# A change to a kernel

A Trainium2 kernel in Tile for eight cores. Each change is traced through the code before it is run; then its result is given, and at the end why.

## The inputs

From the reference program:

~~~python
D_MODEL = 1024
BATCH = 1
SEQ = 2048
DEPTH = 1
GRID_W = 64
CTX_LEN = 256
D_MIX = D_MODEL
D_ATTN = D_MIX // 2
D_POOL = D_MIX - D_ATTN
MLA_HEADS = 4
QK_NOPE_DIM = 128
QK_ROPE_DIM = 64
QK_HEAD_DIM = QK_NOPE_DIM + QK_ROPE_DIM
V_HEAD_DIM = D_ATTN // MLA_HEADS
Q_LORA_RANK = 256
KV_LORA_RANK = 128
ROPE_AXIS_DIM = QK_ROPE_DIM // 2
ROPE_BASE = 10000.0
POOL_WINDOWS = (2, 4, 8, 16)
POOL_GROUPS = len(POOL_WINDOWS)
POOL_GROUP_DIM = D_POOL // POOL_GROUPS
Q_BLOCK = 128
NORM_EPS = 1e-6
OFF_CQ = 0
OFF_CKV = OFF_CQ + Q_LORA_RANK
OFF_KR = OFF_CKV + KV_LORA_RANK
OFF_GA = OFF_KR + QK_ROPE_DIM
OFF_PIN = OFF_GA + D_ATTN
OFF_GP = OFF_PIN + D_POOL
D_IN_PROJ = OFF_GP + D_POOL
kernel_name = "hymba_mla_pool_adaln_prefix"
_drawn_inputs = setup_float32
def setup_float32(seed: int = 0) -> dict:
    key = jax.random.key(0)
    ks = jax.random.split(key, 20)
    f32 = jnp.float32
    nrm = lambda k, shape, s: jax.random.normal(k, shape, f32) * s
    return {
        "x": nrm(ks[0], (BATCH, SEQ, D_MODEL), 1.0),
        "c": nrm(ks[1], (BATCH, D_MODEL), 1.0),
        "ctx": nrm(ks[2], (BATCH, CTX_LEN, D_MODEL), 1.0),
        "c_ctx": nrm(ks[3], (D_MODEL,), 1.0),
        "w_mod": nrm(ks[4], (DEPTH, D_MODEL, 3 * D_MODEL), 0.5 * D_MODEL ** -0.5),
        "b_mod": nrm(ks[5], (DEPTH, 3 * D_MODEL), 0.02),
        "norm_g": 1.0 + nrm(ks[6], (DEPTH, D_MODEL), 0.1),
        "w_in": nrm(ks[7], (DEPTH, D_MODEL, D_IN_PROJ), D_MODEL ** -0.5),
        "q_lora_g": 1.0 + nrm(ks[8], (DEPTH, Q_LORA_RANK), 0.1),
        "w_uq": nrm(ks[9], (DEPTH, Q_LORA_RANK, MLA_HEADS * QK_HEAD_DIM), Q_LORA_RANK ** -0.5),
        "kv_lora_g": 1.0 + nrm(ks[10], (DEPTH, KV_LORA_RANK), 0.1),
        "w_ukv": nrm(ks[11], (DEPTH, KV_LORA_RANK, MLA_HEADS * (QK_NOPE_DIM + V_HEAD_DIM)), KV_LORA_RANK ** -0.5),
        "q_norm_g": 1.0 + nrm(ks[12], (DEPTH, QK_HEAD_DIM), 0.1),
        "k_norm_g": 1.0 + nrm(ks[13], (DEPTH, QK_HEAD_DIM), 0.1),
        "w_pool": nrm(ks[14], (DEPTH, POOL_GROUPS, POOL_GROUP_DIM, POOL_GROUP_DIM), POOL_GROUP_DIM ** -0.5),
        "pool_scale": 1.0 + nrm(ks[15], (DEPTH, D_POOL), 0.1),
        "w_out": nrm(ks[16], (DEPTH, D_MIX, D_MODEL), D_MIX ** -0.5),
    }
def setup_float32(seed=0):
    import zlib
    import numpy as np
    out = dict(_drawn_inputs(seed))
    spreads = {}
    factors = {'ctx': 8.0,
     'c_ctx': 8.0,
     'b_mod': 5.518,
     'norm_g': 2.944,
     'q_lora_g': 8.0,
     'w_uq': 4.885,
     'kv_lora_g': 8.0,
     'q_norm_g': 8.0,
     'k_norm_g': 8.0,
     'pool_scale': 4.402}
    for name, (base, spread) in spreads.items():
        noise = np.random.default_rng([zlib.crc32(name.encode()), seed]).standard_normal(out[name].shape)
        drawn = base * np.exp(spread * noise) if base else spread * noise
        out[name] = __import__('jax').numpy.asarray(drawn.astype(out[name].dtype))
    for name, factor in factors.items():
        out[name] = (out[name] * factor).astype(out[name].dtype)
    return out
def setup_inputs():
    return {k: jnp.asarray(v).astype(jnp.bfloat16) for k, v in setup_float32(0).items()}
~~~

## The kernel

This version passes the check below. Parts that the changes do not touch are left out, as marked.

~~~python
import contextlib
import numpy as np
import concourse.bass as bass
from concourse import mybir
from concourse.libnrt import (
    PhysicalAddress,
    get_dma_mask_from_physical,
    logical_to_physical_core_id,
)
AF = mybir.ActivationFunctionType
ALU = mybir.AluOpType
F32 = mybir.dt.float32
F16 = mybir.dt.float16
BF16 = mybir.dt.bfloat16
AX = mybir.AxisListType
# ... lines 16 to 22 left out
EPS = 1e-6
SCALE = 192.0 ** -0.5
# ... lines 25 to 36 left out
def _rope_table():
# ... lines 38 to 41 left out
    ang = np.concatenate([ar, ar, ac, ac], axis=-1)
    sign = np.concatenate([-np.ones(16), np.ones(16)] * 2).astype(np.float32)
    cs = np.concatenate([np.cos(ang), np.sin(ang) * sign], axis=-1).astype(np.float32)
# ... lines 45 to 59 left out
def _edge_table():
    tab = np.ones((8, 64), np.float32)
    t = np.arange(2048)
    for g, w in enumerate((2, 4, 8, 16)):
# ... lines 64 to 69 left out
def _route(arm, rank):
    phys = logical_to_physical_core_id(arm.logical - arm.logical % 8 + rank, arm.node_id_4)
    pa = PhysicalAddress.from_phys(phys, node_id=arm.node_id_4)
    return pa.pnc, pa.rid, get_dma_mask_from_physical(arm.pa.phys, phys)
def _bcast(ap, axis, n):
    a = ap.unsqueeze(axis)
    shape = list(a.shape)
    shape[axis] = n
    return a.broadcast_to(shape)
def kernel(tc, ins, outs):
    nc = tc.nc
    out = outs[0][0]
    x_d, ctx_d = ins["x"][0], ins["ctx"][0]
    w_in_d = ins["w_in"][0].rearrange("(k p) n -> p k n", p=128)
    w_out_d = ins["w_out"][0].rearrange("(k p) n -> p k n", p=128)
    w_mod_d = ins["w_mod"][0].rearrange("(p k) n -> p k n", p=128)
    const_d = nc.inline_tensor(_const_table(), name="const_tab")
# ... lines 87 to 92 stand in the diff
        sm = top.enter_context(tc.sbuf_pool(name="small", bufs=4))
        mg = cst.tile([128, 8, 6], F32, name="mg")
        kn_g = cst.tile([128, 8, 256], F16, name="kn_g")
        kr_g = cst.tile([128, 8, 256], F16, name="kr_g")
        kx_g = cst.tile([128, 8, 2, 32], F16, name="kx_g")
        q_g = cst.tile([128, 8, 2, 128], F16, name="q_g")
        v_g = cst.tile([128, 16, 129], F16, name="v_g")
# ... lines 100 to 113 stand in the diff
        def P1(name, dt=F32):
            return pp.tile([128, 512 if dt == F32 else 1024], dt, tag="p1", bufs=8, name=name)
        ccv = pro.tile([128, 2, 8], BF16, name="ccv")
        wmod = pro.tile([128, 8, 384], BF16, name="wmod")
        xt = cst.tile([128, 2, 1024], BF16, name="xt")
        con = cst.tile([128, 3, 128], F16, name="con")
        xe = pro.tile([32, 1024], BF16, name="xe")
        bm = pro.tile([1, 384], BF16, name="bm")
        NV = 19
        vec = pro.tile([NV, 128], BF16, name="vec")
        V_NG, V_QL, V_KL, V_PS, V_QN, V_KN, V_QR, V_KR = 0, 8, 10, 11, 15, 16, 17, 18
        wlat = pro.tile([128, 8, 448], BF16, name="wlat")
        wukv = pro.tile([128, 1024], BF16, name="wukv")
        wuq = pro.tile([128, 2, 768], BF16, name="wuq")
        rope = pro.tile([128, 288], F32, name="rope")
        edge = cst.tile([128, 64], F32, name="edge")
        wgate = cst.tile([128, 3, 8, 512], BF16, name="wgate")
        wpool = cst.tile([128, 4, 128], BF16, name="wpool")
        wout = cst.tile([128, 8, 1024], BF16, name="wout")
        def vrow(eng, at, n, src):
            eng.dma_start(out=vec[at : at + n, :], in_=src.rearrange("o (n f) -> (o n) f", f=128))
# ... lines 135 to 141 stand in the diff
        nc.sync.dma_start(out=con[:], in_=const_d[:, :, :])
        nc.gpsimd.dma_start(out=bm[:], in_=ins["b_mod"][0:1, :])
        vrow(nc.gpsimd, V_NG, 8, ins["norm_g"][0:1, :])
        vrow(nc.gpsimd, V_QL, 2, ins["q_lora_g"][0:1, :])
        vrow(nc.gpsimd, V_KL, 1, ins["kv_lora_g"][0:1, :])
        vrow(nc.gpsimd, V_PS, 4, ins["pool_scale"][0:1, :])
        for n_at, r_at, nm_ in ((V_QN, V_QR, "q_norm_g"), (V_KN, V_KR, "k_norm_g")):
            vrow(nc.gpsimd, n_at, 1, ins[nm_][0:1, 0:128])
            nc.sync.dma_start(
                out=vec[r_at : r_at + 1, :].rearrange("p (s d) -> p s d", s=2),
                in_=ins[nm_][0:1, 128:192].unsqueeze(1).broadcast_to([1, 2, 64]),
            )
        ident, jsum, psw = con[:, 0, :], con[:, 1, :], con[:, 2, :]
        ones = cst.tile([128, 512], BF16, name="ones")
# ... lines 156 to 159 left out
        epsc = cst.tile([128, 2], F32, name="epsc")
        nc.vector.memset(epsc[:, 0:1], EPS)
        nc.vector.memset(epsc[:, 1:2], EPS * EPS)
        sqkv = pro.tile([128, 384], BF16, name="sqkv")
        nc.vector.memset(sqkv[:, 288:384], 1.0)
        def warm(n):
# ... lines 166 to 184 stand in the diff
        nc.vector.reciprocal(ec[:], ec[:])
        sc = pro.tile([128, 8, 2], F16, name="sc")
# ... lines 187 to 192 stand in the diff
                nc.tensor.matmul(
                    pm[:, 2 * j : 2 * j + 2], lhsT=wmod[:, k, 128 * j : 128 * j + 128], rhs=sc[:, k, :], start=(k == 0), stop=False
                )
            nc.tensor.matmul(
                pm[:, 2 * j : 2 * j + 2], lhsT=bm[:, 128 * j : 128 * j + 128], rhs=ones[0:1, 0:2], start=False, stop=True
# ... lines 198 to 235 stand in the diff
        nc.tensor.transpose(pv[:, 0:NV], vec[:], identb[:])
        cols = cst.tile([128, NV], F32, name="cols")
        nc.vector.tensor_copy(cols[:], pv[:, 0:NV])
        amul = pro.tile([128, 8, 2], F32, name="amul")
# ... lines 240 to 273 stand in the diff
                    lhsT=wlat[:, k, 128 * j : 128 * j + 128],
                    rhs=hT[:, k, 0:256],
# ... lines 276 to 329 stand in the diff
        for g in range(2):
            nc.tensor.matmul(
                ssk[g][:], lhsT=one, rhs=sqk[:, 2 * g : 2 * g + 2, :].rearrange("p h c -> p (h c)"), start=True, stop=True
# ... lines 333 to 341 stand in the diff
        kx_s = pro.tile([128, 4, 2, 2, 32], F16, name="kx_s")
        krm = pro.tile([128, 288], F32, name="krm")
        groups = [
            (slice(0, 2), slice(0, 256), ssk[0][:]),
            (slice(2, 4), slice(0, 256), ssk[1][:]),
            (slice(0, 4), slice(256, 288), sskc),
        ]
        for i, (hs, csl, ss) in enumerate(groups):
            nh = hs.stop - hs.start
            dst = ak[:, hs, csl]
            nc.vector.scalar_tensor_tensor(
                dst, ss.rearrange("p (h c) -> p h c", h=nh), 1.0 / 192, _bcast(zz[:, csl], 1, nh), op0=ALU.mult, op1=ALU.add
# ... lines 354 to 366 stand in the diff
                lst[g] = P1("q")
                for h in (2 * g, 2 * g + 1):
                    o = 256 * (h % 2)
                    for j in range(2):
                        nc.tensor.matmul(
                            lst[g][:, o : o + 256], lhsT=wsel(j, h), rhs=latq[:, j, :], start=(j == 0), stop=(j == 1)
                        )
                nc.scalar.activation(dst[:, 2 * g : 2 * g + 2, :].rearrange("p h c -> p (h c)"), lst[g][:], AF.Square)
        for g in range(2):
            hs = slice(2 * g, 2 * g + 2)
# ... lines 377 to 384 stand in the diff
        nc.vector.tensor_copy(kx_s[:, :, 1], kx_s[:, :, 0])
        n = 0
        for dst, src in (
            (kn_g[:], kn_s[:].rearrange("p h t c -> p (h t) c")),
            (kr_g[:], kr_s[:].rearrange("p h t c -> p (h t) c")),
            (kx_g[:].rearrange("p r z c -> p r (z c)"), kx_s[:].rearrange("p h t z c -> p (h t) (z c)")),
        ):
            n += cc.remote_dma_broadcast_einops(dst, src, remote_sem=s_k, rearrange="R p S c -> S p R c")
# ... lines 393 to 399 stand in the diff
        qsv = q_s[:].rearrange("p (h t) z (m e) -> p h t z m e", t=2, e=2)
        for g in range(2):
            ssq[g] = P1("ssq")
            hs = slice(2 * g, 2 * g + 2)
            for j in range(2):
                nc.tensor.matmul(ssq[g][:], lhsT=one, rhs=_bcast(sqq[:, j, :], 1, 2), start=(j == 0), stop=False)
            nc.tensor.matmul(ssq[g][:], lhsT=one, rhs=sqn[:, hs, :].rearrange("p h c -> p (h c)"), start=False, stop=False)
            nc.tensor.matmul(ssq[g][:], lhsT=half[:], rhs=sqr[:, hs, :].rearrange("p h c -> p (h c)"), start=False, stop=True)
            av = aq[:, hs, :].rearrange("p h c -> p (h c)")
            nc.scalar.activation(av, ssq[g][:], AF.Ln, scale=1.0 / 192, bias=epsc[:, 1:2])
            nc.scalar.activation(av, av, AF.Exp, scale=-0.5)
            nc.gpsimd.tensor_tensor(csa[:, hs, :], aq[:, hs, :], _bcast(csq[:], 1, 2), op=ALU.mult)
        def perm(ap, t):
            return ap.rearrange("p (h m t e) -> p h m t e", h=2, t=2, e=2)[:, :, :, t, :]
        for g in range(2):
            hs = slice(2 * g, 2 * g + 2)
            av = aq[:, hs, :].rearrange("p h c -> p (h c)")
            cv = csa[:, hs, :].rearrange("p h c -> p (h c)")
            for t in range(2):
                nc.vector.scalar_tensor_tensor(
                    qsv[:, hs, t, 0], perm(qn[g][:], t), gqk[:], perm(av, t), op0=ALU.mult, op1=ALU.mult
                )
            for t in range(2):
                nc.vector.tensor_tensor(qsv[:, hs, t, 1], perm(qr[g][:], t), perm(cv, t), op=ALU.mult)
# ... lines 424 to 433 left out
        nc.vector.memset(vc_s[:, :, :, 128:129], 1.0)
        rv = pro.tile([128, 3], F32, name="rv")
# ... lines 436 to 442 stand in the diff
            nc.tensor.matmul(pvv[:n_, :], lhsT=latkv[:, 128 * t : 128 * t + n_], rhs=wv, start=True, stop=True)
            src = pvv[:n_, :].rearrange("p (h d) -> p h d", h=4)
            d0, d1 = (v_s[:, :, 0, t, 0:128], v_s[:, :, 1, t, 0:128]) if t < 2 else (vc_s[:, :, 0, 0:128], vc_s[:, :, 1, 0:128])
            nc.scalar.activation(d0, src, AF.Copy, scale=rv[:n_, t : t + 1])
# ... lines 447 to 458 left out
        pin = cst.tile([128, 4, 272], F16, name="pin")
        pe_s = cst.tile([128, 4, 16], F16, name="pe_s")
        def feat(j, f, dst):
            for k in range(8):
                nc.tensor.matmul(
                    dst, lhsT=wgate[:, j, k, 128 * f : 128 * f + 128], rhs=hT[:, k, 0:256], start=(k == 0), stop=(k == 7)
                )
        for f2 in range(2):
            ph = P1("ph")
            for f in range(2):
                feat(1, 2 * f2 + f, ph[:, 256 * f : 256 * f + 256])
            nc.scalar.copy(pin[:, 2 * f2 : 2 * f2 + 2, 8:264], ph[:].rearrange("p (f c) -> p f c", f=2))
# ... lines 471 to 479 left out
        nc.sync.dma_start(out=pin[:, :, 0:8], in_=pev[:, bass.ds(pid, 1), :, 8:16].rearrange("p o f c -> p (o f) c"))
        nc.sync.dma_start(out=pin[:, :, 264:272], in_=pev[:, bass.ds(pid + 2, 1), :, 0:8].rearrange("p o f c -> p (o f) c"))
        for w in (wgate[0:1, 0, 0, 0:1], wpool[0:1, 0, 0:1], wout[0:1, 0, 0:1], wout[0:1, 4, 0:1]):
            nc.gpsimd.tensor_copy(w, v_g[0:1, 0, 0:1])
        nc.sync.dma_start(out=wpool[:], in_=ins["w_pool"][0].rearrange("g c d -> c g d"))
        bulk_gate(0)
        nc.sync.dma_start(out=wout[:, 0:4, :], in_=w_out_d[:, 0:4, :])
        nc.sync.dma_start(out=wout[:, 4:8, :], in_=w_out_d[:, 4:8, :])
        grow = cst.tile([128, 1024], F32, name="grow")
        gcol = pro.tile([128, 8], F16, name="gcol")
        nc.vector.tensor_copy(gcol[:], mod[:, 16:24, 0])
        for hf in range(2):
            pgr = P1("pgr")
            for k in range(4):
                nc.tensor.matmul(
                    pgr[:, 128 * k : 128 * k + 128],
                    lhsT=gcol[:, 4 * hf + k : 4 * hf + k + 1].broadcast_to([128, 128]),
                    rhs=ident,
                    start=True,
                    stop=True,
                )
# ... lines 501 to 511 stand in the diff
        def spread(a):
            for z in range(2):
# ... lines 514 to 517 left out
                        for i in range(2):
                            nc.gpsimd.tensor_copy(q1v[:, z, i, b], qgv[:, z, b, 1, :, :, 2 * i : 2 * i + 2])
# ... lines 520 to 526 stand in the diff
            if pc == 0:
                return q_u[0][:, z, 2 * jj : 2 * jj + 2, :].rearrange("p r c -> p (r c)")
            return q_u[1][:, z, pc - 1, 4 * jj : 4 * jj + 4, :].rearrange("p r c -> p (r c)")
        sS, nmt, pS, tS, pTS, poS = {}, {}, {}, {}, {}, {}
        def qk(g):
            ti, u = divmod(g, 3)
            pc, jj = TILES[ti]
            if u == 0:
                nmt[ti] = sm.tile([128, 3], F32, name="nmt")
            s = sS[g] = pa_.tile([128, 1024], F32, tag="s", bufs=2, name="s")
            for c0, cn in ((0, 512), (512, 256)):
                k0 = 768 * u + c0
                for z, kf in ((0, knf), (1, krf)):
                    rhs = kf[:, k0 : k0 + cn] if k0 < 2048 else kx_g[:, :, z, :]
                    nc.tensor.matmul(s[:, c0 : c0 + cn], lhsT=qtile(pc, jj, z), rhs=rhs, start=(z == 0), stop=(z == 1))
# ... lines 542 to 552 stand in the diff
            for j in range(6):
                nc.tensor.transpose(tp[:, 128 * j : 128 * j + 128], p[:, 128 * j : 128 * j + 128], ident)
            pT = pTS[g] = wk.tile([128, 768], F16, name="pT")
# ... lines 556 to 559 left out
        def pv_mm(g):
            ti, u = divmod(g, 3)
            if u == 0:
                poS[ti] = pa_.tile([128, 512], F32, tag="o", bufs=2, name="po")
            pT = pTS.pop(g)
            for j in range(6):
                kt = 6 * u + j
                rhs = v_g[:, kt, :] if kt < 16 else vx_g[:, kt - 16, :]
                nc.tensor.matmul(
                    poS[ti][:, 129 * u : 129 * u + 129], lhsT=pT[:, 128 * j : 128 * j + 128], rhs=rhs, start=(j == 0), stop=(j == 5)
                )
        onS = {}
        def combine(ti):
            po = poS.pop(ti)
            pov = po[:, 0:387].rearrange("p (u d) -> p u d", u=3)
            nm = nmt.pop(ti)
            nmin = sm.tile([128, 1], F32, name="nmin")
            nc.vector.tensor_reduce(nmin[:], nm[:], axis=AX.X, op=ALU.min)
            w = sm.tile([128, 3], F32, name="w")
            nc.scalar.activation(w[:], nm[:], AF.Exp, scale=-1.0, bias=nmin[:])
            lw = sm.tile([128, 3], F32, name="lw")
            nc.vector.tensor_tensor(lw[:], pov[:, :, 128], w[:], op=ALU.mult)
            rt = sm.tile([128, 1], F32, name="rt")
            nc.vector.tensor_reduce(rt[:], lw[:], axis=AX.X, op=ALU.add)
            nc.vector.reciprocal(rt[:], rt[:])
            nc.vector.tensor_scalar(w[:], w[:], rt[:], None, op0=ALU.mult)
# ... lines 586 to 609 stand in the diff
                for k in range(8):
                    ff = 2 * f2 + f
                    nc.tensor.matmul(
                        pg[:, 256 * f : 256 * f + 256],
                        lhsT=wgate[:, j, k, 128 * ff : 128 * ff + 128],
                        rhs=hT[:, k, 0:256],
                        start=(k == 0),
                        stop=(k == 7),
# ... lines 618 to 633 stand in the diff
                cur, width, step = pin[:, g, :], 272, 1
                while step < w:
                    width -= step
                    nx = wk.tile([128, 272], F32, name="win")
                    nc.gpsimd.tensor_tensor(nx[:, 0:width], cur[:, 0:width], cur[:, step : step + width], op=ALU.add)
# ... lines 639 to 641 left out
                for e0, c0 in ((0, 0), (8, 248)):
                    sl = slice(o + c0, o + c0 + 8)
                    nc.gpsimd.tensor_tensor(cur[:, sl], cur[:, sl], edge[:, e0 + 16 * g : e0 + 16 * g + 8], op=ALU.mult)
                nc.gpsimd.tensor_scalar(cur[:, o : o + 256], cur[:, o : o + 256], 1.0 / w, None, op0=ALU.mult)
                nc.gpsimd.tensor_tensor(pooled[:, g, :], cur[:, o : o + 256], pin[:, g, 8:264], op=ALU.subtract)
        def fold(ks):
# ... lines 648 to 653 stand in the diff
                    nc.tensor.matmul(
                        py[:, 256 * g : 256 * g + 256], lhsT=wpool[:, 2 * g2 + g, :], rhs=pooled[:, 2 * g2 + g, :], start=True, stop=True
                    )
                for g in range(2):
                    gg = 2 * g2 + g
                    nc.vector.scalar_tensor_tensor(
                        brp[:, gg, :],
                        py[:, 256 * g : 256 * g + 256],
                        cols[:, V_PS + gg : V_PS + gg + 1],
                        sg[:, 1, gg, :],
# ... lines 664 to 666 left out
                yield
        def rows_base(a, hf):
            pb = FB("pb")
            sl = slice(512 * hf, 512 * hf + 512)
            for g in range(4):
                nc.tensor.matmul(
                    pb[:], lhsT=brp[:, g, 128 * a : 128 * a + 128], rhs=wout[:, 4 + g, sl], start=(g == 0), stop=(g == 3)
                )
                if g == 1:
                    yield
            nc.vector.tensor_tensor(base[:, a, sl], pb[:], grow[:, sl], op=ALU.mult)
            nc.gpsimd.tensor_tensor(base[:, a, sl], base[:, a, sl], xt[:, a, sl], op=ALU.add)
            yield
# ... lines 680 to 683 left out
        yo = at.tile([128, 2, 1024], BF16, name="yo")
        bra = at.tile([128, 2, 4, 128], F16, name="bra")
        def send_o(pc):
            n = cc.remote_dma_broadcast_einops(o_g[pc][:], o_s[pc][:], remote_sem=s_o[pc], rearrange="R p S c -> S p R c")
            cc.wait_inc(s_o[pc], n, acquire=[o_g[pc][:]])
        def mult_o(pc):
            a, ih = PIECES[pc]
            p0, p1 = (0, 128) if pc == 0 else (64 * ih, 64 * ih + 64)
            if pc == 0:
                bv = bra[:, 0].rearrange("p h (i t c) -> p t h i c", i=2, t=2)
                ov = o_g[0][:].rearrange("p (h t) (i c) -> p t h i c", t=2, i=2)
                sv = sg[:, 0, :, 0:128].rearrange("p h (i t c) -> p t h i c", i=2, t=2)
                for t in range(2):
                    nc.vector.tensor_tensor(bv[:, t], ov[:, t], sv[:, t], op=ALU.mult)
            else:
                nc.vector.tensor_tensor(
                    bra[:, 1, :, p0:p1],
                    o_g[pc][:].rearrange("p (h t) c -> p h (t c)", t=2),
                    sg[:, 0, :, 128 + p0 : 128 + p1],
                    op=ALU.mult,
                )
        def project(pc):
            a, ih = PIECES[pc]
            p0, p1 = (0, 128) if pc == 0 else (64 * ih, 64 * ih + 64)
            for hf in range(2):
                py_ = FB("py_") if pc < 2 or hf else pa_.tile([128, 512], F32, tag="o", bufs=2, name="py_")
                sl = slice(512 * hf, 512 * hf + 512)
                for h in range(4):
                    nc.tensor.matmul(py_[0:p1, :], lhsT=bra[:, a, h, 0:p1], rhs=wg[:, h, sl], start=(h == 0), stop=(h == 3))
                    if h == 1 and pc < 2:
                        yield
                nc.vector.tensor_tensor(yo[p0:p1, a, sl], py_[p0:p1, :], base[p0:p1, a, sl], op=ALU.add)
                if pc < 2:
                    yield
# ... lines 718 to 724 stand in the diff
                    routing_id=rid,
                    dma_engine_mask=mask,
                )
            for arm in tc.SwitchCoreId([POOL, SP], n=128):
# ... lines 729 to 746 stand in the diff
        late = []
        spread(0)
# ... lines 749 to 751 left out
        softmax(1)
        windows()
# ... lines 754 to 781 stand in the diff
            pass
        for it in late:
            for _ in it:
                pass
        combine(7)
# ... lines 787 to 789 left out
        for _ in project(2):
            pass
~~~

## The check

Each version is built for the chip and then run in the instruction-level simulator with its race detector on. The run must end, and the outputs must be finite and agree with the reference within bounds. A version can fail by a data race, a semaphore race, a deadlock, NaN or inf, wrong values, a read of memory that it has not written, or a refusal by the build. The simulator fills memory that was never written with NaN and refuses most reads of bytes that still belong to an earlier tile. Tile gives a tile its slot at its first write; tiles of one tag take their slots in the order in which the code first writes them, while other ready work may be reordered; a deadlock over slots is found when the kernel is built.

## Change 1, to the kernel above

~~~diff
--- before.py
+++ after.py
@@ -87,6 +87,7 @@
     rope_d = nc.inline_tensor(_rope_table(), name="rope_tab")
     edge_d = nc.inline_tensor(_edge_table(), name="edge_tab")
     vctx_d = nc.dram_tensor("vctx_land", [8, 32, 129], F16)
+    yg_d = nc.dram_tensor("rows_land", [2, 8, 128, 1024], BF16)
     nc.scalar.preload_act_table_set("natural_log_exp_and_others")
     with contextlib.ExitStack() as top:
         cst = top.enter_context(tc.sbuf_pool(name="const", bufs=1))
@@ -100,14 +101,16 @@
         vx_g = cst.tile([128, 2, 129], F16, name="vx_g")
         pe_g = cst.tile([128, 10, 64], F16, name="pe_g")
         o_g = [cst.tile([128, 8, w], F16, name=f"o_g{i}") for i, w in enumerate((64, 32, 32))]
-        yg = [cst.tile([128, 8, 1024], BF16, name=f"yg{a}") for a in range(2)]
-        ygp = [yg[0][:], yg[1][0:64], yg[1][64:128]]
+        ygp = [yg_d[0], yg_d[1, :, 0:64], yg_d[1, :, 64:128]]
         land = [mg[:], kn_g[:], kr_g[:], kx_g[:], q_g[:], v_g[:], vctx_d[:, :, :], pe_g[:, 1:9, :]]
-        land += [o[:] for o in o_g] + [y[:] for y in yg]
+        land += [o[:] for o in o_g] + [yg_d[:, :, :, :]]
         cc = top.enter_context(tc.collective(replica_groups=GROUPS, shared_outs=land, sems=11))
         s_mod, s_k, s_q, s_v, s_pe = cc.sems[0:5]
         s_o, s_y = cc.sems[5:8], cc.sems[8:11]
         top.enter_context(tc.manual_schedule(engines={PE, ACT, DVE, POOL}))
+        q_u = [cst.tile([128, 2, 8, 64], F16, name="q_u0"), cst.tile([128, 2, 2, 8, 32], F16, name="q_u1")]
+        o_s = [cst.tile([128, 8, w], F16, name=f"o_s{i}") for i, w in enumerate((64, 32, 32))]
+        wk = top.enter_context(tc.sbuf_pool(name="work", bufs=3))
         pro_st = contextlib.ExitStack()
         pro = pro_st.enter_context(tc.sbuf_pool(name="pro", bufs=1))
         pp = pro_st.enter_context(tc.psum_pool(name="psum0", bufs=1))
@@ -135,7 +138,7 @@
         nc.scalar.dma_start(out=wmod[:, 0:4, :], in_=w_mod_d[:, 0:4, :])
         nc.scalar.dma_start(out=wmod[:, 4:8, :], in_=w_mod_d[:, 4:8, :])
         nc.sync.dma_start(out=ccv[:, 0, :], in_=ins["c"][0, :].rearrange("(p k) -> p k", p=128))
-        nc.sync.dma_start(out=ccv[:, 1, :], in_=ins["c_ctx"][:].rearrange("(p k) -> p k", p=128))
+        nc.gpsimd.dma_start(out=ccv[:, 1, :], in_=ins["c_ctx"][:].rearrange("(p k) -> p k", p=128))
         nc.sync.dma_start(out=xt[:, 0, :], in_=x_d[0:128, :])
         nc.sync.dma_start(out=xt[:, 1, :], in_=x_d[128:256, :])
         nc.sync.dma_start(out=xe[:], in_=ctx_d[:, :])
@@ -166,19 +169,9 @@
             pw = P1("pw")
             for _ in range(n):
                 nc.tensor.matmul(pw[:], lhsT=one, rhs=ones[:], start=True, stop=True)
-        nc.vector.tensor_copy(wlat[0:1, 0, 0:1], wmod[0:1, 4, 0:1])
-        nc.sync.dma_start(out=wlat[:, :, 128:448], in_=w_in_d[:, :, 128:448])
-        nc.sync.dma_start(out=wlat[:, :, 0:128], in_=w_in_d[:, :, 0:128])
-        nc.sync.dma_start(out=wukv[:], in_=ins["w_ukv"][0])
-        pid = nc.sync.partition_id()
-        nc.sync.dma_start(out=rope[:], in_=rope_d[bass.ds(pid, 1), :, :].rearrange("o p c -> (o p) c"))
-        nc.sync.dma_start(out=wuq[:], in_=ins["w_uq"][0].rearrange("(k p) n -> p k n", p=128))
-        nc.sync.dma_start(out=edge[:], in_=edge_d[bass.ds(pid, 1), :].broadcast_to([128, 64]))
         def bulk_gate(j):
             nc.sync.dma_start(out=wgate[:, j], in_=w_in_d[:, :, O_GA + 512 * j : O_GA + 512 * j + 512])
-        bulk_gate(1)
-        bulk_gate(2)
-        warm(5)
+        warm(8)
         ec = pro.tile([128, 16], F32, name="ec")
         nc.scalar.activation(ec[:], ccv[:].rearrange("p c k -> p (c k)"), AF.Exp, scale=-1.0)
         nc.vector.tensor_scalar(ec[:], ec[:], 1.0, None, op0=ALU.add)
@@ -187,6 +180,8 @@
         nc.vector.tensor_tensor(
             sc[:].rearrange("p k c -> p c k"), ec[:].rearrange("p (c k) -> p c k", c=2), ccv[:], op=ALU.mult
         )
+        nc.vector.tensor_copy(wlat[0:1, 0, 128:129], sc[0:1, 0, 0:1])
+        nc.sync.dma_start(out=wlat[:, :, 128:448], in_=w_in_d[:, :, 128:448])
         pm = P1("pm")
         for j in range(3):
             for k in range(8):
@@ -198,38 +193,45 @@
             )
         m = pro.tile([128, 6], F32, name="m")
         nc.vector.tensor_copy(m[:], pm[:, 0:6])
+        nc.vector.tensor_copy(wlat[0:1, 0, 0:1], m[0:1, 0:1])
+        nc.sync.dma_start(out=wlat[:, :, 0:128], in_=w_in_d[:, :, 0:128])
+        nc.sync.dma_start(out=wukv[:], in_=ins["w_ukv"][0])
+        pid = nc.sync.partition_id()
+        nc.sync.dma_start(out=rope[:], in_=rope_d[bass.ds(pid, 1), :, :].rearrange("o p c -> (o p) c"))
+        nc.sync.dma_start(out=wuq[:], in_=ins["w_uq"][0].rearrange("(k p) n -> p k n", p=128))
+        nc.sync.dma_start(out=edge[:], in_=edge_d[bass.ds(pid, 1), :].broadcast_to([128, 64]))
+        bulk_gate(1)
+        bulk_gate(2)
         n = cc.remote_dma_broadcast_einops(mg[:], m[:], remote_sem=s_mod, repeat="R p f -> S p R f")
         cc.wait_inc(s_mod, n, acquire=[mg[:]])
         mod = mg[:].rearrange("p r (j c) -> p (r j) c", c=2)
         xn = pro.tile([128, 2, 1024], F16, name="xn")
         xen = pro.tile([32, 1024], F16, name="xen")
-        junk = pro.tile([128, 2, 1024], BF16, name="junk")
         ssx = pro.tile([128, 3], F32, name="ssx")
         rx = pro.tile([128, 3], F32, name="rx")
         def rstd(j, n_):
             nc.scalar.activation(rx[:n_, j : j + 1], ssx[:n_, j : j + 1], AF.Ln, scale=1.0 / 1024, bias=epsc[:n_, 0:1])
             nc.scalar.activation(rx[:n_, j : j + 1], rx[:n_, j : j + 1], AF.Exp, scale=-0.5)
-        nc.scalar.activation(junk[:, 0, :], xt[:, 0, :], AF.Square, accum_out=ssx[:, 0:1])
+        nc.scalar.activation(xn[:, 0, :], xt[:, 0, :], AF.Square, accum_out=ssx[:, 0:1])
         rstd(0, 128)
         nc.vector.scalar_tensor_tensor(
-            junk[:, 1, :], xt[:, 1, :], 1.0, xt[:, 1, :], op0=ALU.mult, op1=ALU.mult, accum_out=ssx[:, 1:2]
+            xn[:, 1, :], xt[:, 1, :], 1.0, xt[:, 1, :], op0=ALU.mult, op1=ALU.mult, accum_out=ssx[:, 1:2]
         )
         nc.vector.tensor_scalar(xn[:, 0, :], xt[:, 0, :], rx[:, 0:1], None, op0=ALU.mult)
-        nc.scalar.activation(junk[:32, 0, :], xe[:], AF.Square, accum_out=ssx[:32, 2:3])
+        nc.scalar.activation(xen[:], xe[:], AF.Square, accum_out=ssx[:32, 2:3])
         rstd(1, 128)
         rstd(2, 32)
         nc.vector.tensor_scalar(xn[:, 1, :], xt[:, 1, :], rx[:, 1:2], None, op0=ALU.mult)
         nc.vector.tensor_scalar(xen[:], xe[:], rx[:32, 2:3], None, op0=ALU.mult)
-        warm(3)
-        pts = [P1("pt", F16) for _ in range(3)]
-        for a in range(3):
+        warm(5)
+        pts = [P1("pt", F16) for _ in range(2)]
+        ptc = P1("ptc", F16)
+        for a in range(2):
             for k in range(8):
-                sl = slice(128 * k, 128 * k + 128)
-                o = 288 * (k % 3) + 128 * a
-                if a < 2:
-                    nc.tensor.transpose(pts[k // 3][:, o : o + 128], xn[:, a, sl], ident)
-                else:
-                    nc.tensor.transpose(pts[k // 3][:, o : o + 32], xen[:, sl], ident[0:32, 0:32])
+                o = 256 * (k % 4) + 128 * a
+                nc.tensor.transpose(pts[k // 4][:, o : o + 128], xn[:, a, 128 * k : 128 * k + 128], ident)
+        for k in range(8):
+            nc.tensor.transpose(ptc[:, 32 * k : 32 * k + 32], xen[:, 128 * k : 128 * k + 128], ident[0:32, 0:32])
         identb = pro.tile([NV, NV], BF16, name="identb")
         nc.vector.tensor_copy(identb[:], ident[0:NV, 0:NV])
         pv = pp.tile([128, 1024], BF16, tag="p1", bufs=8, name="pv")
@@ -240,34 +242,48 @@
         nc.vector.tensor_scalar(amul[:], mod[:, 8:16, :], 1.0, None, op0=ALU.add)
         nc.vector.tensor_tensor(amul[:], amul[:], _bcast(cols[:, V_NG : V_NG + 8], 2, 2), op=ALU.mult)
         wkr = pro.tile([128, 8, 128], BF16, name="wkr")
-        wqr = pro.tile([128, 2, 4, 128], BF16, name="wqr")
+        wqr = pro.tile([128, 2, 4, 128], F16, name="wqr")
         kr_w = wlat[:, :, 384:448]
         nc.gpsimd.tensor_copy(wkr[:, :, 0:64], kr_w)
         for b in range(2):
             for s in range(2):
                 o, i_ = 32 * b + 16 * s, 32 * b + 16 * (1 - s)
                 nc.gpsimd.tensor_copy(wkr[:, :, 64 + o : 80 + o], kr_w[:, :, i_ : i_ + 16])
+        wkv = pro.tile([128, 1024], F16, name="wkv")
+        nc.gpsimd.tensor_scalar(wkv[:], wukv[:], cols[:, V_KL : V_KL + 1], None, op0=ALU.mult)
+        wq = pro.tile([128, 2, 768], F16, name="wq")
         for j in range(2):
-            qr_w = wuq[:, j, :].rearrange("p (h d) -> p h d", h=4)[:, :, 128:192]
+            nc.gpsimd.tensor_scalar(wq[:, j, :], wuq[:, j, :], cols[:, V_QL + j : V_QL + j + 1], None, op0=ALU.mult)
+        for j in range(2):
+            qr_w = wq[:, j, :].rearrange("p (h d) -> p h d", h=4)[:, :, 128:192]
             nc.gpsimd.tensor_copy(wqr[:, j, :, 0:64], qr_w)
             for b in range(2):
                 for s in range(2):
                     o, i_ = 32 * b + 16 * s, 32 * b + 16 * (1 - s)
                     nc.gpsimd.tensor_copy(wqr[:, j, :, 64 + o : 80 + o], qr_w[:, :, i_ : i_ + 16])
+        grc = pro.tile([128, 2], BF16, name="grc")
+        nc.vector.tensor_copy(grc[:], pv[:, V_QR : V_QR + 2])
+        psg = P1("psg")
+        nc.tensor.matmul(psg[:, 0:2], lhsT=psw, rhs=grc[:], start=True, stop=True)
+        gsw = pro.tile([128, 2], F32, name="gsw")
+        nc.vector.tensor_copy(gsw[:], psg[:, 0:2])
+        nc.vector.tensor_scalar(gsw[:, 0:1], gsw[:, 0:1], -SCALE, None, op0=ALU.mult)
+        csq = pro.tile([128, 256], F32, name="csq")
+        csk = pro.tile([128, 288], F32, name="csk")
         hT = cst.tile([128, 8, 288], F16, name="hT")
         lkv, lkr, lq = P1("lkv"), P1("lkr"), P1("lq")
         for k in range(8):
-            src = pts[k // 3][:, 288 * (k % 3) : 288 * (k % 3) + 288]
+            src = pts[k // 4][:, 256 * (k % 4) : 256 * (k % 4) + 256]
             nc.vector.tensor_scalar(
-                hT[:, k, 0:256], src[:, 0:256], amul[:, k, 0:1], mod[:, k, 0:1], op0=ALU.mult, op1=ALU.add
+                hT[:, k, 0:256], src, amul[:, k, 0:1], mod[:, k, 0:1], op0=ALU.mult, op1=ALU.add
             )
             nc.scalar.activation(
-                hT[:, k, 256:288], src[:, 256:288], AF.Identity, scale=amul[:, k, 1:2], bias=mod[:, k, 1:2]
+                hT[:, k, 256:288], ptc[:, 32 * k : 32 * k + 32], AF.Identity, scale=amul[:, k, 1:2], bias=mod[:, k, 1:2]
             )
             f = dict(start=(k == 0), stop=(k == 7))
             nc.tensor.matmul(lkv[:, 0:288], lhsT=wlat[:, k, 256:384], rhs=hT[:, k, :], **f)
             nc.tensor.matmul(lkr[:, 0:288], lhsT=wkr[:, k, :], rhs=hT[:, k, :], **f)
-        for j in range(2):
+        def lq_mm(j):
             for k in range(8):
                 nc.tensor.matmul(
                     lq[:, 256 * j : 256 * j + 256],
@@ -276,54 +292,42 @@
                     start=(k == 0),
                     stop=(k == 7),
                 )
+        lq_mm(0)
         ckv_p, kr_p = lkv[:, 0:288], lkr[:, 0:288]
         latkv = pro.tile([128, 288], F16, name="latkv")
-        nc.vector.tensor_scalar(latkv[:], ckv_p, cols[:, V_KL : V_KL + 1], None, op0=ALU.mult)
-        nc.scalar.activation(sqkv[:, 0:288], ckv_p, AF.Square)
+        nc.vector.tensor_copy(latkv[:], ckv_p)
+        nc.vector.tensor_scalar(csk[:], rope[:], gsw[:, 1:2], None, op0=ALU.mult)
         sqkr = pro.tile([128, 288], BF16, name="sqkr")
         nc.scalar.activation(sqkr[:], kr_p, AF.Square)
-        grc = pro.tile([128, 2], BF16, name="grc")
-        nc.vector.tensor_copy(grc[:], pv[:, V_QR : V_QR + 2])
-        psg = P1("psg")
-        nc.tensor.matmul(psg[:, 0:2], lhsT=psw, rhs=grc[:], start=True, stop=True)
-        gsw = pro.tile([128, 2], F32, name="gsw")
-        nc.vector.tensor_copy(gsw[:], psg[:, 0:2])
-        csq = pro.tile([128, 256], F32, name="csq")
-        csk = pro.tile([128, 288], F32, name="csk")
-        nc.vector.tensor_scalar(csk[:], rope[:], gsw[:, 1:2], None, op0=ALU.mult)
+        nc.scalar.activation(sqkv[:, 0:288], latkv[:], AF.Square)
         tk = pro.tile([128, 288], F16, name="tk")
         nc.vector.tensor_tensor(tk[:], kr_p, csk[:], op=ALU.mult)
         k4 = [P1("k4a"), P1("k4b")]
         kc = P1("kc")
         for h in range(4):
-            wk_ = wukv[:, 256 * h : 256 * h + 128]
+            wk_ = wkv[:, 256 * h : 256 * h + 128]
             o = 256 * (h % 2)
             nc.tensor.matmul(k4[h // 2][:, o : o + 256], lhsT=wk_, rhs=latkv[:, 0:256], start=True, stop=True)
         for h in range(4):
-            wk_ = wukv[:, 256 * h : 256 * h + 128]
+            wk_ = wkv[:, 256 * h : 256 * h + 128]
             nc.tensor.matmul(kc[:, 32 * h : 32 * h + 32], lhsT=wk_, rhs=latkv[:, 256:288], start=True, stop=True)
         for t in range(3):
             nc.tensor.matmul(kc[:, 128 + t : 129 + t], lhsT=sqkv[:, 128 * t : 128 * t + 128], rhs=ones[:, 0:1], start=True, stop=True)
         stm, sts = P1("stm"), P1("sts")
         nc.tensor.matmul(stm[:, 0:288], lhsT=one, rhs=sqkv[:, 0:288], start=True, stop=True)
         nc.tensor.matmul(sts[:, 0:288], lhsT=half[:], rhs=sqkr[:], start=True, stop=True)
-        latq = pro.tile([128, 2, 256], F16, name="latq")
-        for j in range(2):
-            nc.vector.tensor_scalar(
-                latq[:, j, :], lq[:, 256 * j : 256 * j + 256], cols[:, V_QL + j : V_QL + j + 1], None, op0=ALU.mult
-            )
         sqk = pro.tile([128, 4, 256], BF16, name="sqk")
         sqkc = pro.tile([128, 128], BF16, name="sqkc")
         for g in range(2):
             nc.scalar.activation(sqk[:, 2 * g : 2 * g + 2, :].rearrange("p h c -> p (h c)"), k4[g][:], AF.Square)
         nc.scalar.activation(sqkc[:], kc[:, 0:128], AF.Square)
         sqq = pro.tile([128, 2, 256], BF16, name="sqq")
-        nc.scalar.activation(sqq[:].rearrange("p j c -> p (j c)"), lq[:], AF.Square, scale=float((0.75 * EPS) ** 0.5))
         mb = pro.tile([128, 288], F32, name="mb")
         nc.vector.tensor_scalar(mb[:], stm[:, 0:288], 1.0 / 128, EPS, op0=ALU.mult, op1=ALU.add)
         zz = pro.tile([128, 288], F32, name="zz")
         nc.vector.tensor_scalar(zz[:], sts[:, 0:288], 1.0 / 192, EPS, op0=ALU.mult, op1=ALU.add)
-        nc.vector.tensor_tensor(zz[:], zz[:], mb[:], op=ALU.mult)
+        nc.gpsimd.tensor_tensor(zz[:], zz[:], mb[:], op=ALU.mult)
+        lq_mm(1)
         krd = P1("krd")
         nc.tensor.matmul(krd[:, 0:288], lhsT=jsum, rhs=tk[:], start=True, stop=True)
         ssk = [P1("ssk0"), P1("ssk1")]
@@ -333,9 +337,12 @@
             )
         sskc = kc[:, 256:384]
         nc.tensor.matmul(sskc, lhsT=one, rhs=sqkc[:], start=True, stop=True)
+        latq = pro.tile([128, 2, 256], F16, name="latq")
+        nc.vector.tensor_copy(latq[:].rearrange("p j c -> p (j c)"), lq[:])
         sqm = pro.tile([128, 288], F32, name="sqm")
         nc.scalar.activation(sqm[:], mb[:], AF.Ln)
         nc.scalar.activation(sqm[:], sqm[:], AF.Exp, scale=0.5)
+        nc.scalar.activation(sqq[:], latq[:], AF.Square, scale=float((0.75 * EPS) ** 0.5))
         ak = pro.tile([128, 4, 288], F32, name="ak")
         kn_s = pro.tile([128, 4, 2, 256], F16, name="kn_s")
         kr_s = pro.tile([128, 4, 2, 256], F16, name="kr_s")
@@ -354,13 +361,12 @@
             )
             nc.scalar.activation(dst, dst, AF.Ln)
             nc.scalar.activation(dst, dst, AF.Exp, scale=-0.5)
-            if i == 0:
-                nc.vector.tensor_tensor(krm[:], krd[:, 0:288], sqm[:], op=ALU.mult)
+        nc.vector.tensor_tensor(krm[:], krd[:, 0:288], sqm[:], op=ALU.mult)
         qn, qr, ssq = [None] * 2, [None] * 2, [None] * 2
         sqn = pro.tile([128, 4, 256], BF16, name="sqn")
         sqr = pro.tile([128, 4, 256], BF16, name="sqr")
         for lst, wsel, dst in (
-            (qn, lambda j, h: wuq[:, j, 192 * h : 192 * h + 128], sqn),
+            (qn, lambda j, h: wq[:, j, 192 * h : 192 * h + 128], sqn),
             (qr, lambda j, h: wqr[:, j, h, :], sqr),
         ):
             for g in range(2):
@@ -377,8 +383,12 @@
             a_ = ak[:, hs, 0:256]
             nc.vector.tensor_tensor(kn_s[:, hs, 0, :], k4[g][:].rearrange("p (h c) -> p h c", h=2), a_, op=ALU.mult)
             nc.vector.tensor_tensor(kr_s[:, hs, 0, :], _bcast(krm[:, 0:256], 1, 2), a_, op=ALU.mult)
-            nc.vector.tensor_copy(kn_s[:, hs, 1, :], kn_s[:, hs, 0, :])
-            nc.vector.tensor_copy(kr_s[:, hs, 1, :], kr_s[:, hs, 0, :])
+            if g == 0:
+                nc.gpsimd.tensor_copy(kn_s[:, hs, 1, :], kn_s[:, hs, 0, :])
+                nc.gpsimd.tensor_copy(kr_s[:, hs, 1, :], kr_s[:, hs, 0, :])
+            else:
+                nc.gpsimd.tensor_copy(kn_s[:, hs, 1, :], kn_s[:, hs, 0, :])
+                nc.vector.tensor_copy(kr_s[:, hs, 1, :], kr_s[:, hs, 0, :])
         a_ = ak[:, :, 256:288]
         nc.vector.tensor_tensor(kx_s[:, :, 0, 0, :], kc[:, 0:128].rearrange("p (h c) -> p h c", h=4), a_, op=ALU.mult)
         nc.vector.tensor_tensor(kx_s[:, :, 0, 1, :], _bcast(krm[:, 256:288], 1, 4), a_, op=ALU.mult)
@@ -393,7 +403,9 @@
         cc.wait_inc(s_k, n, acquire=[kn_g[:], kr_g[:], kx_g[:]])
         nc.vector.tensor_scalar(csq[:], rope[:, 0:256], gsw[:, 0:1], None, op0=ALU.mult)
         gqk = pro.tile([128, 1], F32, name="gqk")
-        nc.vector.tensor_tensor(gqk[:], cols[:, V_QN : V_QN + 1], cols[:, V_KN : V_KN + 1], op=ALU.mult)
+        nc.vector.scalar_tensor_tensor(
+            gqk[:], cols[:, V_QN : V_QN + 1], -SCALE, cols[:, V_KN : V_KN + 1], op0=ALU.mult, op1=ALU.mult
+        )
         aq = pro.tile([128, 4, 256], F32, name="aq")
         csa = pro.tile([128, 4, 256], F32, name="csa")
         q_s = pro.tile([128, 8, 2, 128], F16, name="q_s")
@@ -436,7 +448,7 @@
         nc.vector.tensor_scalar(rv[:], kc[:, 128:131], 1.0 / 128, EPS, op0=ALU.mult, op1=ALU.add)
         nc.scalar.activation(rv[:], rv[:], AF.Ln)
         nc.scalar.activation(rv[:], rv[:], AF.Exp, scale=-0.5)
-        wv = wukv[:].rearrange("p (h s d) -> p h s d", h=4, s=2)[:, :, 1, :]
+        wv = wkv[:].rearrange("p (h s d) -> p h s d", h=4, s=2)[:, :, 1, :]
         for t in range(3):
             n_ = 128 if t < 2 else 32
             pvv = P1("pvv")
@@ -501,11 +513,9 @@
             nc.scalar.copy(grow[:, 512 * hf : 512 * hf + 512], pgr[:])
         pro_st.close()
         at = top.enter_context(tc.sbuf_pool(name="att", bufs=1))
-        wk = top.enter_context(tc.sbuf_pool(name="work", bufs=3))
         pa_ = top.enter_context(tc.psum_pool(name="psum1", bufs=1))
         def FB(name):
             return pa_.tile([128, 512], F32, tag="f", bufs=1, name=name)
-        q_u = [at.tile([128, 2, 8, 64], F16, name="q_u0"), at.tile([128, 2, 2, 8, 32], F16, name="q_u1")]
         qgv = q_g[:].rearrange("p r z (b m a w) -> p z b a r m w", b=2, a=2, w=4)
         q0v = q_u[0][:].rearrange("p z m (r b w) -> p z b r m w", r=8, b=2)
         q1v = q_u[1][:].rearrange("p z i m (r b e) -> p z i b r m e", r=8, b=2)
@@ -520,7 +530,6 @@
         knf = kn_g[:].rearrange("p r c -> p (r c)")
         krf = kr_g[:].rearrange("p r c -> p (r c)")
         PIECES = ((0, 0), (1, 0), (1, 1))
-        o_s = [at.tile([128, 8, w], F16, name=f"o_s{i}") for i, w in enumerate((64, 32, 32))]
         TILES = [(0, j) for j in range(4)] + [(1, 0), (1, 1), (2, 0), (2, 1)]
         NU = 24
         def qtile(pc, jj, z):
@@ -542,11 +551,9 @@
         def softmax(g):
             ti, u = divmod(g, 3)
             s, nm = sS.pop(g), nmt[ti][:, u : u + 1]
-            mx = sm.tile([128, 1], F32, name="mx")
-            nc.vector.tensor_reduce(mx[:], s[:, 0:768], axis=AX.X, op=ALU.max)
-            nc.vector.tensor_scalar(nm, mx[:], -SCALE, None, op0=ALU.mult)
+            nc.vector.tensor_reduce(nm, s[:, 0:768], axis=AX.X, op=ALU.min)
             p = pS[g] = wk.tile([128, 768], F16, name="p")
-            nc.scalar.activation(p[:], s[:, 0:768], AF.Exp, scale=SCALE, bias=nm)
+            nc.scalar.activation(p[:], s[:, 0:768], AF.Exp, scale=-1.0, bias=nm)
         def flip(g):
             p = pS.pop(g)
             tp = pa_.tile([128, 1024], F16, tag="t", bufs=1, name="tp")
@@ -586,24 +593,27 @@
             acc = wk.tile([128, 128], F32, name="acc")
             nc.vector.tensor_scalar(acc[:], pov[:, 0, 0:128], w[:, 0:1], None, op0=ALU.mult)
             nc.vector.scalar_tensor_tensor(acc[:], pov[:, 1, 0:128], w[:, 1:2], acc[:], op0=ALU.mult, op1=ALU.add)
-            on = onS[ti] = wk.tile([128, 128], F16, name="on")
+            on = wk.tile([128, 128], F16, name="on")
+            onS[ti] = (on, po)
             nc.vector.scalar_tensor_tensor(on[:], pov[:, 2, 0:128], w[:, 2:3], acc[:], op0=ALU.mult, op1=ALU.add)
         def o_out(ti):
             pc, jj = TILES[ti]
-            to = pa_.tile([128, 1024], F16, tag="t", bufs=1, name="to")
-            nc.tensor.transpose(to[:, 0:128], onS.pop(ti)[:], ident)
+            on, po = onS.pop(ti)
+            to = po[:, 448:512].bitcast(F16)
+            nc.tensor.transpose(to, on[:], ident)
             if pc == 0:
                 dst = o_s[0][:, 2 * jj : 2 * jj + 2, :].rearrange("p r (w b) -> p r b w", b=16)
-                src = to[:, 0:128].rearrange("p (r b w) -> p r b w", r=2, b=16)
+                src = to.rearrange("p (r b w) -> p r b w", r=2, b=16)
             else:
                 dst = o_s[pc][:, 4 * jj : 4 * jj + 4, :].rearrange("p r (e b) -> p r b e", b=16)
-                src = to[:, 0:128].rearrange("p (r b e) -> p r b e", r=4, b=16)
+                src = to.rearrange("p (r b e) -> p r b e", r=4, b=16)
             nc.vector.tensor_copy(dst, src)
         sg = at.tile([128, 2, 4, 256], F16, name="sg")
         pooled = at.tile([128, 4, 256], F16, name="pooled")
         brp = at.tile([128, 4, 256], F16, name="brp")
         wg = at.tile([128, 4, 1024], F16, name="wg")
         base = at.tile([128, 2, 1024], F32, name="base")
+        pend = []
         def gates(j, f2):
             pg = FB("pg")
             for f in range(2):
@@ -618,16 +628,20 @@
                     )
                     if k % 4 == 3 and (f, k) != (1, 7):
                         yield
-            e = wk.tile([128, 512], F32, name="e")
-            gh = wk.tile([128, 512], F16, name="gh")
-            nc.scalar.activation(e[:], pg[:], AF.Exp, scale=-1.0)
+            e = wk.tile([128, 512], F32, bufs=2, name="e")
+            gh = wk.tile([128, 512], F16, bufs=2, name="gh")
             nc.vector.tensor_copy(gh[:], pg[:])
+            def act0():
+                nc.scalar.activation(e[:], gh[:], AF.Exp, scale=-1.0)
+            def act1():
+                nc.scalar.activation(e[:], e[:], AF.Ln, bias=1.0)
+            def act2():
+                nc.scalar.activation(e[:], e[:], AF.Exp, scale=-1.0)
+                nc.gpsimd.tensor_tensor(
+                    sg[:, j // 2, 2 * f2 : 2 * f2 + 2, :].rearrange("p f c -> p (f c)"), gh[:], e[:], op=ALU.mult
+                )
+            pend.extend([act0, act1, act2])
             yield
-            nc.scalar.activation(e[:], e[:], AF.Ln, bias=1.0)
-            nc.scalar.activation(e[:], e[:], AF.Exp, scale=-1.0)
-            nc.gpsimd.tensor_tensor(
-                sg[:, j // 2, 2 * f2 : 2 * f2 + 2, :].rearrange("p f c -> p (f c)"), gh[:], e[:], op=ALU.mult
-            )
         def windows():
             for g in range(4):
                 w = 2 << g
@@ -648,6 +662,8 @@
             for k in ks:
                 nc.gpsimd.tensor_tensor(wg[:, k, :], wout[:, k, :], grow[:], op=ALU.mult)
         def pool_mix():
+            while pend:
+                pend.pop(0)()
             for g2 in range(2):
                 py = FB("py")
                 for g in range(2):
@@ -718,7 +734,7 @@
             for arm in tc.SwitchCoreId([POOL], n=128):
                 pnc, rid, mask = _route(arm, 0)
                 cc.remote_dma(
-                    yg[a][p0:p1, arm.logical % 8, :],
+                    yg_d[a, arm.logical % 8, p0:p1, :],
                     yo[p0:p1, a, :],
                     remote_sem=s_y[pc],
                     pid=pnc,
@@ -729,18 +745,18 @@
                 if arm.logical % 8 == 0:
                     cc.wait_inc(s_y[pc], n_in, acquire=[ygp[pc]])
                     nc.sync.dma_start(
-                        out=out.rearrange("(r a p) f -> a p r f", r=8, a=2)[a, p0:p1], in_=yg[a][p0:p1]
+                        out=out.rearrange("(r a p) f -> a r p f", r=8, a=2)[a, :, p0:p1], in_=ygp[pc]
                     )
             yield
         def fillers():
             yield from gates(2, 0)
             yield from gates(2, 1)
+            yield from gates(0, 0)
             yield from pool_mix()
-            yield from gates(0, 0)
             yield from gates(0, 1)
+            yield from rows_base(0, 0)
             fold((0, 1, 2, 3))
-            for hf in range(2):
-                yield from rows_base(0, hf)
+            yield from rows_base(0, 1)
             for hf in range(2):
                 yield from rows_base(1, hf)
         fill = fillers()
@@ -754,28 +770,32 @@
         spread(1)
         for g in range(NU):
             flip(g)
-            if g % 3 == 0 and g > 0:
-                combine(g // 3 - 1)
             if g + 2 < NU:
                 qk(g + 2)
                 softmax(g + 2)
-            nf = 2 if g < 12 else 1
-            for _ in range(nf):
+            if g % 3 == 0 and g > 0:
+                combine(g // 3 - 1)
+            for _ in range(2 if len(pend) > 2 else 1):
+                if pend:
+                    pend.pop(0)()
+            for _ in range(2 if g < 10 else 1):
                 if next(fill, 0) == 0 and late:
                     if next(late[0], 0) == 0:
                         late.pop(0)
             pv_mm(g)
-            if g % 3 == 0 and g > 0:
+            if g % 3 == 1 and g > 1:
                 ti = g // 3 - 1
                 o_out(ti)
                 if ti == 3:
                     send_o(0)
                 if ti == 5:
                     send_o(1)
-            if g == 14:
+            if g == 15:
+                while pend:
+                    pend.pop(0)()
                 mult_o(0)
                 late.append(project(0))
-            if g == 20:
+            if g == 21:
                 mult_o(1)
                 late.append(project(1))
         for _ in fill:
~~~

### Trace

1. Hunks in order.
- `yg_d` [2,8,128,1024] BF16 DRAM replaces the SBUF `yg`; `ygp` and `land` are rebuilt on it.
- `q_u`, `o_s` move to `cst`; pool `wk` opens before `pro`.
- The `c_ctx` load goes to the gpsimd queue.
- `wlat`, `wukv`, `rope`, `wuq`, `edge` and gate loads move behind `sc` and `m`; warm counts change.
- `junk` goes; `xn`, `xen` take the squares.
- `pts` becomes two banks plus `ptc`.
- Latent gains move into `wkv`, `wq`, `wqr` (F16); `psg`/`gsw` move up; `lq` is split in two calls.
- `-SCALE` moves into `gsw[:,0:1]` and `gqk`; `zz` and some copies go to POOL; `krm` moves after the groups.
- Softmax takes a min; `o_out` transposes into columns 448:512 of `po`.
- Gate activations are queued in `pend`; the filler order and loop timing change; rows go through DRAM.

2. Row landing. The sender writes `yg_d[a, arm.logical % 8, p0:p1, :]`, shape [128,1024] or [64,1024], like `yo[p0:p1, a, :]`. The receiver takes `ygp[pc]`: `yg_d[0]` is [8,128,1024] for piece 0, `yg_d[1,:,0:64]` and `[1,:,64:128]` for the others. The output view is now `a r p f` indexed `[a, :, p0:p1]`, giving [8,128 or 64,1024]; order r, p, f agrees on both sides. Is the read ordered after arrival? `cc.wait_inc(s_y[pc], n_in, acquire=[ygp[pc]])` stands before it, with a semaphore per piece, and the three regions are disjoint. The Trainium skill's DMA page says that only the full completion count shows all data landed; how `n_in` is formed is unprinted and unchanged.

3. Load gates. `nc.vector.tensor_copy(wlat[0:1, 0, 128:129], sc[0:1, 0, 0:1])` is followed by the DMA of columns 128:448, which covers that element; the `m` copy is covered by 0:128. Can the sync queue stall for ever? `sc` needs `ccv` (row 0 sync, earlier; row 1 gpsimd) and `m` needs `wmod` (ACT queue) and `bm` (gpsimd). None sits behind the gated loads. `pid` is defined before its first use at `rope`.

4. Squares. `xn[:,0,:]` gets x squared by ACT with fp32 `ssx` as accumulator, and is then overwritten by the DVE product from `xt`, not from itself. `xen` squares ctx with factor 8: about 40 squared is 1600, inside F16. The reads of `xn` by the transposes follow the second write.

5. Transposes. k=0,a=0 writes `pts[0]` 0:128; k=3,a=1 writes 896:1024; k=7,a=1 writes `pts[1]` 896:1024. The reader takes `256 * (k % 4)`, the same places. `ptc` uses 32k, up to 256. 1024 F16 is exactly 2 KiB. DVE reads `pts`, ACT reads `ptc`: different banks.

6. Does any `p1` tile wait on a later one? First-write order: pw, pm, pw, pt, pt, ptc, pv, psg, lkv, lkr, lq, k4a, k4b, kc, stm, sts, krd, ssk0, ssk1, qn, qn, qr, qr. In strict rotation `lkv` reuses the first pw, `lq` the second pw, k4a pt0, stm pv, sts psg, krd lkv, ssk0 lkr, ssk1 lq. The last is new: `lq` is now freed by the DVE copy into `latq`, written after the ssk matmuls. That copy needs only `lq_mm(1)`, which PE issues before krd; the DVE work before it (`mb`, first `zz`) needs stm and sts, also earlier. So the DVE reaches the copy without ssk1, and no cycle exists. Taking free slots instead, lq, k4a, k4b, kc, krd, ssk0, ssk1 are seven. For `qr`, krd and ssk leave through the groups and `krm`, none of which needs `qn`.

7. Gains. Column `V_KL` scales `wkv` rows, the contraction rows of `latkv`; `V_QL + j` scales `wq[:, j]`, matching `latq[:, j]`. `wqr` copies from `wq` after scaling. `wv` reads `wkv`, so v keeps its gain. Squares read unscaled latents, as before. All paired operands are F16. POOL reads only SBUF here, with fp32 [128,1] scalars, so the no-PSUM rule holds for `wkv`, `wq`, `zz` and the `kn_s` copies. `lq_mm(1)` starts a group in the same bank as `lq_mm(0)`: the Trainium skill's PSUM page says a start clears bits, not data, and group 0 is already finished.

8. Sign. Non-rope q carries `-SCALE` through `gqk`, rope q through `gsw[:,0:1]` into `csq`, `csa`, `qsv[...,1]`. `gsw[:,1:2]` for `csk` is untouched. Hence s = -logit; min gives -max; `Exp, scale=-1.0, bias=nm` is exp(logit - max). `combine` uses min of `nm` and exp(-nm + nmin), the same meaning as before. One more F16 rounding of the weights costs about 2^-11 relative, small beside logits of spread near 64.

9. `po` sharing. `pov` uses 0:387; `to` is 64 fp32 words = 128 F16 at byte 1792, unit step and even length. Does the transpose harm an open sum? `combine(0)` is at g=3, `o_out(0)` at g=4; all three groups of po 0 ended at g=2. `on` follows every read of `pov`. Slots: po 1 is first written at g=3, po 2 at g=6 after `o_out(0)` at g=4. Middle: po 5 starts at g=15, po 3 is freed at g=13. Last: po 7 at g=21, po 5 freed at g=19. Two slots suffice; `py_` of piece 2 uses one freed by `o_out(6)` at g=22 or by the tail. The tail lines 787-789 are left out.

10. `pend`. Each gate takes four filler steps.
- g=1 completes gates(2,0); g=2 runs two acts, g=3 the third.
- g=3 completes gates(2,1); acts at g=4 and g=5.
- g=5 completes gates(0,0), the third `gh`: the first was read out at g=3, so two buffers suffice.
- g=6 runs two acts, then `pool_mix` drains the rest before it reads `sg[:,1]`.
- Steps 15 to 18 end gates(0,1) at g=8; acts at g=9 and g=10.
- `fold` is issued at g=10; rows_base(1,1) ends at g=15.

`mult_o(0)` at g=15 thus finds `sg[:,0]` complete, after `send_o(0)` at g=13. `project(0)` starts at g=16, after `fold` and `base`. `mult_o(1)` at g=21 follows `send_o(1)` at g=19. FB has one slot; each filler finishes its tile before the next, and projects run only after the filler is exhausted.

11. Space. Const loses 32 KiB and gains about 6 KiB. `wk` at about 20 KiB now overlaps `pro`; `pro` loses 4 KiB and gains about 5 KiB. The net is a fall. PSUM after `pro`: s four banks, t one, f one, o two, making eight.

12. Weighing. No fault was followed to a failure. The riskiest new access is the F16 transpose into `po[:, 448:512]`, closed by `onS[ti] = (on, po)` holding the tile and by the g%3 == 1 timing. Remaining doubt lies with the DRAM landing's build checks and the lines left out. The forecast is that it passes.

Verdict before the run: it passes the check (chance of passing: 81 in 100).

### Result

The version passed the check.

## Why change 1 passed

A near version read memory that it had not written, or went out of bounds:

~~~text
concourse.bass_interp.WorkerFailure: Worker process crashed during simulation: 1 (exit code 1), 2 (exit code 1), 3 (exit code 1), 4 (exit code 1), 5 (exit code 1), 6 (exit code 1), 7 (exit code 1), 8 (exit code 1)
Worker 1 raised RuntimeError: Attempt to read data for sbuf tensor sg_611 (id: 88) accessed memory that's potentially conflicting with
- wmod_132 (line 120, id: 23)
(The other workers' errors are in this exception's `raised`, and on stderr.)
~~~

From that version to this one:

~~~diff
--- before.py
+++ after.py
@@ -663,4 +663,6 @@
                 nc.gpsimd.tensor_tensor(wg[:, k, :], wout[:, k, :], grow[:], op=ALU.mult)
         def pool_mix():
+            while pend:
+                pend.pop(0)()
             for g2 in range(2):
                 py = FB("py")
@@ -774,6 +776,7 @@
             if g % 3 == 0 and g > 0:
                 combine(g // 3 - 1)
-            if pend:
-                pend.pop(0)()
+            for _ in range(2 if len(pend) > 2 else 1):
+                if pend:
+                    pend.pop(0)()
             for _ in range(2 if g < 10 else 1):
                 if next(fill, 0) == 0 and late:
@@ -789,4 +792,6 @@
                     send_o(1)
             if g == 15:
+                while pend:
+                    pend.pop(0)()
                 mult_o(0)
                 late.append(project(0))
~~~

The weakest place is the queue `pend`: `act2` is the only writer of `sg`, but it now runs only when popped, while `pool_mix` reads `sg[:, 1, gg, :]` by filler count.

Near version, one pop per trip:
- gates(2,0) is queued at g=1, popped at g=2, 3, 4.
- gates(2,1) is queued at g=3; `act0` runs at g=5, `act1` at g=6, `act2` only at g=7.
- Filler steps 13 and 14, at g=6, are the two trips of `pool_mix`. The second reads `sg` rows 2 and 3, not yet written. Their slot lies on bytes of `wmod` from the closed `pro` pool. The message names `sg` and `wmod`, not the reader; by these counts this is the only printed read of `sg` that comes before its write, as `mult_o(0)` at g=15 finds `sg[:,0]` complete at g=13.

This version: `for _ in range(2 if len(pend) > 2 else 1)` pops two at g=2 and g=4, so `act2` of gates(2,1) runs at g=5, one trip ahead. `while pend` in `pool_mix` also holds the order whatever the pace; by count it only pops the last act of gates(0,0). Either of these two edits alone seems enough (not run); the third, the drain at g=15, pops nothing by count, since `pend` is empty after g=10 here.

The rule comes from the checker and the message: most reads of a tile need a write of those bytes first in code order.

The trace in hindsight. Step 10 decided it, by counting queue pops against filler steps up to `pool_mix` at g=6. Recounted: four yields per gate, gates(0,0) queued at g=5, gates(0,1) at g=8, `fold` at g=10, rows ending at g=15, eight banks, 32 KiB lost and 6 KiB gained in `cst`.

Step 10 credits the drain before `sg[:,1]` is read; its own counts already place that write at g=5.

Step 2 leaves how `n_in` is formed open, and step 9 the tail; steps 10 and 11 also pass over left-out lines. The pass settles the build's acceptance of the DRAM landing and the absence of a race in the simulator, and nothing about the chip.

To carry over. When a producer's instructions are moved into a queue that a loop pops, count pops against the reader's loop trip, or find a drain before the read.
